# A change to a kernel

A Trainium2 kernel in Tile. Each change is traced through the code before it is run; then its result is given, and at the end why.

## The inputs

From the reference program:

~~~python
D_MODEL = 1024
BATCH = 1
SEQ = 512
DEPTH = 1
CHUNK = 64
Q_BLOCK = 128
EPS = 1e-6
D_FF = 2816
A_HEADS = 8
A_HEAD_DIM = 64
A_Q_W = A_HEADS * A_HEAD_DIM
IDX_HEADS = 8
IDX_DIM = 64
TOPK_MAX = 256
B_HEADS = 8
QK_NOPE = 64
QK_ROPE = 32
V_DIM = 64
Q_LORA = 384
KV_LORA = 256
B_V_W = B_HEADS * V_DIM
ROPE_THETA = 10000.0
NUM_BUCKETS = 32
MAX_DISTANCE = 128
IN_SIZES = (A_Q_W, A_HEAD_DIM, A_HEAD_DIM, IDX_HEADS * IDX_DIM, IDX_DIM, IDX_HEADS,
            Q_LORA, KV_LORA, QK_ROPE, 2 * D_MODEL)
IN_COLS = sum(IN_SIZES)
N_ADA = 9
kernel_name = "hybrid_dsa_mla_macaron_block"
_drawn_inputs = setup_inputs
def setup_inputs(seed: int = 0) -> dict:
    key = jax.random.key(seed)
    ks = jax.random.split(key, 32)
    f32 = jnp.float32
    def nrm(k, shape, fan_in, mult=1.0):
        return jax.random.normal(k, shape, f32) * (mult * fan_in ** -0.5)
    def gain(k, shape):
        return 1.0 + 0.05 * jax.random.normal(k, shape, f32)
    x = jax.random.normal(ks[0], (BATCH, SEQ, D_MODEL), f32)
    c = jax.random.normal(ks[1], (BATCH, D_MODEL), f32)
    start = jax.random.randint(ks[2], (BATCH, 1), 0, 4096, dtype=jnp.int32)
    positions = start + jnp.arange(SEQ, dtype=jnp.int32)[None, :]
    L = DEPTH
    return {
        "x": x,
        "c": c,
        "positions": positions,
        "w_ada": nrm(ks[3], (L, D_MODEL, N_ADA * D_MODEL), D_MODEL, 0.5),
        "b_ada": 0.02 * jax.random.normal(ks[4], (L, N_ADA * D_MODEL), f32),
        "g_ffn1": gain(ks[5], (L, D_MODEL)),
        "w_ffn1_in": nrm(ks[6], (L, D_MODEL, 2 * D_FF), D_MODEL),
        "w_ffn1_down": nrm(ks[7], (L, D_FF, D_MODEL), D_FF),
        "g_mix": gain(ks[8], (L, D_MODEL)),
        "w_in": nrm(ks[9], (L, D_MODEL, IN_COLS), D_MODEL),
        "g_cq": gain(ks[10], (L, Q_LORA)),
        "w_uq": nrm(ks[11], (L, Q_LORA, B_HEADS * (QK_NOPE + QK_ROPE)), Q_LORA),
        "g_ckv": gain(ks[12], (L, KV_LORA)),
        "w_uk": nrm(ks[13], (L, KV_LORA, B_HEADS * QK_NOPE), KV_LORA),
        "w_uv": nrm(ks[14], (L, KV_LORA, B_HEADS * V_DIM), KV_LORA),
        "rel_bias": 0.5 * jax.random.normal(ks[15], (NUM_BUCKETS, A_HEADS), f32),
        "w_o_a": nrm(ks[16], (L, A_Q_W, D_MODEL), A_Q_W),
        "w_o_b": nrm(ks[17], (L, B_V_W, D_MODEL), B_V_W),
        "w_out": nrm(ks[18], (L, D_MODEL, D_MODEL), D_MODEL),
        "g_ffn2": gain(ks[19], (L, D_MODEL)),
        "w_ffn2_in": nrm(ks[20], (L, D_MODEL, 2 * D_FF), D_MODEL),
        "w_ffn2_down": nrm(ks[21], (L, D_FF, D_MODEL), D_FF),
        "g_final": gain(ks[22], (D_MODEL,)),
    }
def setup_inputs(seed=0):
    import zlib
    import numpy as np
    out = dict(_drawn_inputs(seed))
    spreads = {}
    factors = {'b_ada': 3.915,
     'g_ffn1': 6.529,
     'g_mix': 8.0,
     'g_cq': 8.0,
     'w_uq': 3.235,
     'g_ckv': 8.0,
     'w_uk': 3.659,
     'rel_bias': 4.91,
     'g_ffn2': 7.391}
    for name, (base, spread) in spreads.items():
        noise = np.random.default_rng([zlib.crc32(name.encode()), seed]).standard_normal(out[name].shape)
        drawn = base * np.exp(spread * noise) if base else spread * noise
        out[name] = __import__('jax').numpy.asarray(drawn.astype(out[name].dtype))
    for name, factor in factors.items():
        out[name] = (out[name] * factor).astype(out[name].dtype)
    return out
~~~

## The kernel

This version passes the check below. Parts that the changes do not touch are left out, as marked.

~~~python
import contextlib
import math
import numpy as np
import concourse.bass as bass
from concourse import mybir
from concourse.masks import make_identity
F32 = mybir.dt.float32
F32R = mybir.dt.float32r
BF16 = mybir.dt.bfloat16
I32 = mybir.dt.int32
AF = mybir.ActivationFunctionType
ALU = mybir.AluOpType
AX = mybir.AxisListType
P = 128
S = 512
D = 1024
KD = D // P
FF = 2816
NP_FF = FF // P
THIRDS = ((0, 8), (8, 15), (15, 22))
FIRST = 3
NH = 8
NEG = -1e30
EPS = 1e-6
TOPK = 128
LATER = 10 ** 6
ALL = slice(0, S)
HALVES = (slice(0, S // 2), slice(S // 2, S))
SPLIT = 3
URGENT = 2
EARLY = 2
POOL_K = range(1, KD)
POS_AT, T5_0, T5_N, ADA_N = 1, 8, 40, 41
SLOTS = {1: 74, 2: 13}
CAPS = {"x": 8, "h": 16, "hid": 20, "sg": 2, "mt0": 2, "mt256": 2, "nrm": 5, "wst": 3, "whi": 5, "wlo": 5, "ust": 2, "uhi": 2, "ulo": 2, "ada": 3, "junk": 1,
        "sc": 2, "t5m": 8, "t5o": 2, "t5i": 2, "t5d": 1, "t5w": 3, "thr": 2, "posf": 1, "ang": 2, "rope": 2,
        "qi": 8, "ki": 2, "ka": 2, "v": 2, "kr": 2, "qa": 8, "lat": 5, "cq": 10, "vb": 8, "score": 3, "mask": 3,
        "m8": 2, "widx": 1, "rl": 3, "gl": 2, "pair": 8, "pe": 4, "pA": 6, "pTA": 4, "bias": 3, "pB": 6, "pTB": 4,
        "oa": 8, "ob": 8, "gate": 4, "y": 16, "out": 4}
N_BANKS = 8
GATES = (8, 2, 2, 2, 2)
TINY = {"norm": 16, "sc": 1, "top": 4, "mla": 9, "dsa": 9}
BANK_CAPS = {"mm": 6, "rn": 2, "t5": 1, "ix": 2, "mg": 2, "uk": 2, "sa": 2, "sb": 2, "tpa": 1, "tpb": 1, "ava": 1, "avb": 1}
T5_BUCKETS = [15, 14, 13, 12, 11, 10, 9, 8, 7, 6, 5, 4, 3, 2, 1, 0,
              17, 18, 19, 20, 21, 22, 23, 24, 25, 26, 27, 28, 29, 30, 31]
T5_FROM = [-3.0e38, -90, -63, -45, -31, -22, -15, -11, -7, -6, -5, -4, -3, -2, -1, 0,
           1, 2, 3, 4, 5, 6, 7, 8, 12, 16, 23, 32, 46, 64, 91, 3.0e38]
V_BADA, V_G1, V_GM, V_G2, V_GF, V_GCQ, V_GCKV = 0, 72, 80, 88, 96, 104, 107
C_THR, C_FREQ, C_SGN, C_T5S, C_T5W, V_C, V_END = 109, 110, 111, 112, 113, 241, 257
def _mt(w):
    k, m = w.shape
    return w.reshape(k // P, P, m // P, P).transpose(2, 1, 0, 3)
def _prep(inp):
    a = {}
    f = lambda n: np.asarray(inp[n])[0]
    a["xT"] = f("x").T.reshape(KD, P, S)
    a["c"] = np.asarray(inp["c"])
    pos = np.asarray(inp["positions"]).astype(np.int32)
    a["posq"] = np.repeat(pos.reshape(P, 4).T, 32, axis=0)
    a["posk"] = pos.reshape(1, S)
    w = f("w_ada")
    a["w_ada"] = w.T.reshape(72, P, D)
    a["w_ada0"] = np.stack([_mt(w[:, j * P:(j + 1) * P])[0] for k in range(EARLY) for j in (KD + k, k)]).reshape(-1, P, D)
    col = lambda v: np.asarray(v).reshape(-1, P).T
    for n in (1, 2):
        w = _mt(f(f"w_ffn{n}_in"))
        first = np.stack([w[i + NP_FF * j] for i in range(FIRST) for j in (0, 1)])
        a[f"w{n}a"] = first.transpose(2, 1, 0, 3).reshape(KD, P, FIRST * 2 * P)
        a[f"w{n}b"] = np.stack([w[:NP_FF], w[NP_FF:]], axis=1)[FIRST:].reshape(-1, 2, P, KD * P)
        wd = f(f"w_ffn{n}_down").reshape(NP_FF, P, KD, P).transpose(2, 1, 0, 3)
        for t, (lo, hi) in enumerate(THIRDS):
            a[f"w{n}d{t}"] = wd[:, :, lo:hi].reshape(KD, P, (hi - lo) * P)
    w = f("w_in")
    o = np.cumsum([0, 512, 64, 64, 512, 64, 8, 384, 256, 32, 2048])
    qa, ka, va, qi, ki, wi, cq, ckv, kr, gt = (w[:, o[i]:o[i + 1]] for i in range(10))
    a["wia"] = np.concatenate([qi, ki, ka, va, kr, wi], axis=1).reshape(KD, P, 744)
    a["wib"] = _mt(np.concatenate([qa, cq, ckv, gt], axis=1)).reshape(-1, P, KD * P)
    uq = f("w_uq").reshape(384, NH, 96)
    nope = uq[:, :, :64].reshape(384, 512)
    pe = uq[:, :, 64:].reshape(384, 256)
    sw = np.concatenate([uq[:, :, 80:], uq[:, :, 64:80]], axis=2).reshape(384, 256)
    a["wuq"] = _mt(np.concatenate([nope, pe, sw], axis=1)).reshape(8, P, 384)
    a["wuk"] = _mt(f("w_uk")).reshape(4, P, 256)
    a["wuv"] = f("w_uv").reshape(2, P, 512).transpose(1, 0, 2).reshape(P, 1024)
    a["woa"] = _mt(f("w_o_a")).reshape(KD, P, 512)
    a["wob"] = _mt(f("w_o_b")).reshape(KD, P, 512)
    a["wout"] = _mt(f("w_out")).reshape(KD, P, D)
    rb = np.asarray(inp["rel_bias"])
    step = np.zeros((4, 4, 32, 4, NH), rb.dtype)
    for q in range(4):
        step[0, q, :31, q] = step[2, q, :31, q] = rb[T5_BUCKETS]
        step[1, q, 1:31, q] = step[3, q, 1:31, q] = rb[T5_BUCKETS[:-1]]
        step[3, q, 0, q] = rb[T5_BUCKETS[-1]]
    con = np.zeros((P, 4), np.float32)
    p = np.arange(P)
    con[:, 0] = np.array(T5_FROM, np.float32)[p % 32]
    freqs = np.float32(10000.0) ** (np.float32(-2) * np.arange(16, dtype=np.float32) / np.float32(32))
    con[:, 1] = freqs[p % 16]
    con[:, 2] = np.where(p % 32 < 16, -1.0, 1.0)
    con[:, 3] = np.where(p % 32 == 0, 1.0, -1.0)
    a["vecs"] = np.concatenate(
        [col(f("b_ada")), col(f("g_ffn1")), col(f("g_mix")), col(f("g_ffn2")),
         col(inp["g_final"]), col(f("g_cq")), col(f("g_ckv")), con,
         step.reshape(4, P, 32).transpose(1, 0, 2).reshape(P, P),
         np.repeat(col(np.asarray(inp["c"])[0]), 2, axis=1)], axis=1)
    return {k: np.ascontiguousarray(v) for k, v in a.items()}
UNIT = 512
BANK = 0
DSIZE = {F32: 4, F32R: 4, I32: 4, BF16: 2}
class View:
    def __init__(self, buf, chain, p, off, dims, dt):
        self.buf, self.chain, self.p, self.off, self.dims, self.dt = buf, chain, p, off, dims, dt
    def __getitem__(self, idx):
        idx = idx if isinstance(idx, tuple) else (idx,)
# ... lines 115 to 118 left out
        i0 = idx[0]
        if isinstance(i0, slice):
            a, b, _ = i0.indices(p[1] - p[0])
            p = (p[0] + a, p[0] + b)
        else:
            p = (p[0] + i0, p[0] + i0 + 1)
        for n, (st, size) in enumerate(self.dims):
            i = idx[n + 1] if n + 1 < len(idx) else slice(None)
            if isinstance(i, slice):
                a, b, c = i.indices(size)
                off += a * st
# ... lines 130 to 133 left out
    def rearrange(self, pat, **kw):
        dims = None
        if self.dims is not None and len(self.dims) == 1 and pat.startswith("p ("):
            (st, size), j = self.dims[0], next(iter(kw.values()))
            dims = [(st * (size // j), j), (st, size // j)]
        return View(self.buf, self.chain + [("rearrange", pat, kw)], self.p, self.off, dims, self.dt)
    def bitcast(self, dt):
        return View(self.buf, self.chain + [("bitcast", dt)], self.p, self.off, self.dims, dt)
    @property
    def n(self):
        return math.prod(s for _, s in self.dims)
    def box(self):
        if self.dims is None:
            return 0, 1 << 30, 0, 1 << 30
        return (*self.p, self.off, self.off + sum(st * (s - 1) for st, s in self.dims) + 1)
    def real(self):
        ap = self.buf.base()
        for kind, *a in self.chain:
            if kind == "get":
                ap = ap[a[0]]
            elif kind == "bitcast":
                ap = ap.bitcast(a[0])
            else:
                ap = ap.rearrange(a[0], **a[1])
        return ap
class Buf(View):
    def __init__(self, name, shape, dt, tag, fixed=None):
        dims, st = [], 1
        for d in reversed(shape[1:]):
            dims.insert(0, (st, d))
            st *= d
        super().__init__(self, [], (0, shape[0]), 0, dims, dt)
        self.name, self.shape, self.tag, self.fixed = name, shape, tag, fixed
        self.units = -(-st * DSIZE[dt] // (4 * UNIT)) if fixed is None else 0
        self.writes, self.reads, self.left, self.slot, self.where = [], [], 0, None, None
        self.freed, self.queued, self.group = 0.0, False, []
    def base(self):
        return self.slot if self.fixed is None else self.fixed
# ... lines 172 to 174 left out
def _overlap(a, b):
    return a[0] < b[1] and b[0] < a[1] and a[2] < b[3] and b[2] < a[3]
def _covers(a, b):
    return a[0] <= b[0] and a[1] >= b[1] and a[2] <= b[2] and a[3] >= b[3]
class Engine:
    def __init__(self, plan, name, nc_engine):
        self.plan, self.name, self.nc_engine = plan, name, nc_engine
    def __getattr__(self, fn):
        return lambda *a, **k: self.plan.record(self.name, self.nc_engine, fn, a, k)
class Plan:
    AHEAD, SHARE = 120.0, 0.7
    LAT = {"pe": 200.0, "act": 135.0, "dve": 130.0, "pool": 100.0, "dma": 910.0}
    LAT_TO = {("pe", "pe"): 0.0, ("act", "pe"): 165.0, ("dve", "pe"): 256.0, ("dve", "pool"): 155.0,
              ("act", "dma"): 70.0, ("dve", "dma"): 70.0, ("pe", "dma"): 70.0, ("dma", "pe"): 1000.0}
    def __init__(self, nc):
        self.ops, self.prio, self.wait, self.urgent = [], 0, None, ()
        self.tensor, self.scalar = Engine(self, "pe", nc.tensor), Engine(self, "act", nc.scalar)
        self.vector, self.gpsimd = Engine(self, "dve", nc.vector), Engine(self, "pool", nc.gpsimd)
        self.sync = Engine(self, "sp", nc.sync)
    @contextlib.contextmanager
    def after(self, op):
        self.wait = op
        yield
        self.wait = None
    def record(self, eng, nc_engine, fn, args, kw):
# ... lines 200 to 209 left out
        op.prio, self.prio, op.urgent = self.prio, self.prio + 1, self.urgent and eng in self.urgent
# ... lines 211 to 237 left out
        if eng == "pe":
            self.last_pe = op
        if self.wait and op.eng == "dma":
            deps[id(self.wait)] = self.wait
        op.bufs = list(bufs.values())
# ... lines 243 to 257 left out
        small = any(v.n == 1 and v.buf is not ins[0].buf for v in ins[1:])
# ... lines 259 to 270 left out
    def order(self):
# ... lines 272 to 288 left out
        while len(done) < len(self.ops):
# ... lines 290 to 335 left out
            for u in op.users:
                u.left -= 1
                lat = self.LAT_TO.get((e, u.eng), self.LAT[e])
                u.ready = max(u.ready, op.end + lat)
                if not u.left:
                    ready[u.eng].append(u)
        return sorted(done, key=lambda o: o.start)
    def slot_time(self, b, tags, head, live):
        if tags[b.tag][head[b.tag]] is not b:
            return 1e18
        if len(live[b.tag]) >= (CAPS.get(b.tag) or BANK_CAPS[b.tag]):
            return 1e18
        return min((t for c in self.classes(b) for t, i in self.free[c]), default=1e18)
    @staticmethod
    def classes(b):
        return (BANK,) if b.tag in BANK_CAPS else [c for c in SLOTS if c >= b.units]
    def take(self, b, live, s):
        for c in self.classes(b):
            now = [f for f in self.free[c] if f[0] <= s]
            if now:
                f = min(now)
                self.free[c].remove(f)
                b.where = (c, f[1])
                live[b.tag].append(b)
                return
    def give(self, b, live):
        self.free[b.where[0]].append((b.freed, b.where[1]))
        live[b.tag].remove(b)
    def issue(self, cp, pp):
        banks = [pp.tile([P, S], F32, name=f"bank{i}") for i in range(N_BANKS)]
        real = lambda v: v.real() if isinstance(v, View) else v
        for op in self.order():
            for b in op.allocs:
                if b.slot is None:
                    c, i = b.where
                    b.slot = banks[i] if c == BANK else cp.tile(list(b.shape), b.dt, name=b.name, tag=f"slot{c}_{i}", bufs=1)
            op.fn(*[real(v) for v in op.args], **{k: real(v) for k, v in op.kw.items()})
class Block:
    def __init__(self, tc, nc, A, out):
        self.tc, self.real_nc, self.A, self.out = tc, nc, A, out
        self.nc = Plan(nc)
    def g(self, name, dt=F32, shape=(P, S), tag=None):
        return Buf(name, tuple(shape), dt, tag)
    def small(self, kind, n=4):
        ring = self.tiny.setdefault(kind, [[], 0])
        if len(ring[0]) < TINY[kind]:
            name = f"tiny_{kind}{len(ring[0])}"
            ring[0].append(Buf(name, (P, 16), F32, None, self.cp.tile([P, 16], F32, name=name)))
        ring[1] += 1
        return ring[0][(ring[1] - 1) % TINY[kind]][:, 0:n]
    def bank(self, name, tag):
        return Buf(name, (P, S), F32, tag)
    @contextlib.contextmanager
    def later(self):
        self.nc.prio += LATER
        yield
        self.nc.prio -= LATER
    @contextlib.contextmanager
    def urgent(self, *engines):
        self.nc.urgent = engines or ("act", "dve", "pe")
        yield
        self.nc.urgent = ()
    def split(self, hi, lo, src):
        self.nc.scalar.copy(hi, src)
        self.nc.vector.tensor_tensor(lo, src, hi.bitcast(F32), op=ALU.subtract)
    def weights(self, src, name, n=D, tag="w"):
        w = D if tag == "w" else S
        st = self.g(f"ws_{name}", shape=(P, w), tag=tag + "st")
        hi = self.g(f"wh_{name}", F32R, shape=(P, w), tag=tag + "hi")
        lo = self.g(f"wl_{name}", F32R, shape=(P, w), tag=tag + "lo")
        self.nc.sync.dma_start(st[:, :n], src)
        self.split(hi[:, :n], lo[:, :n], st[:, :n])
        return hi, lo
    def mm3(self, ps, wh, wl, xh, xl, start, stop, hh=True):
        mm = self.nc.tensor.matmul
        if hh:
            mm(ps, wh, xh, start=start, stop=False)
        mm(ps, wh, xl, start=False, stop=False)
        mm(ps, wl, xh, start=False, stop=stop)
    def proj(self, w, x, nk, name, tag, cols=ALL):
        hi, lo = w
        ps = self.bank(name, tag)
        for k in range(nk):
            c = slice(k * P, (k + 1) * P)
            self.mm3(ps[:, cols], hi[:, c], lo[:, c], x[k][0][:, cols], x[k][1][:, cols], k == 0, k == nk - 1)
        return ps
    def squares(self, norm, t, cols=ALL):
        nc = self.nc
        n = norm["n"] = norm["n"] + 1
        if n == 1:
            norm["acc"] = self.g(f"acc_{norm['name']}", tag="nrm")
            nc.scalar.activation(norm["acc"], t, AF.Square)
            return
        sq = self.g(f"sq_{norm['name']}{n}", tag="nrm")
        nc.scalar.activation(sq[:, cols], t[:, cols], AF.Square)
        nc.vector.tensor_tensor(norm["acc"][:, cols], norm["acc"][:, cols], sq[:, cols], op=ALU.add)
    def rms(self, norm, cols=ALL):
        nc = self.nc
        name = f"{norm['name']}_{cols.start}"
        j0, j1 = cols.start // P, cols.stop // P
        ms = self.bank(f"ms_{name}", "rn")
        for j in range(j0, j1):
            nc.tensor.matmul(ms[:, 2 * j:2 * j + 2], norm["acc"][:, j * P:(j + 1) * P], self.ones_n[norm["dim"]],
                             start=True, stop=True)
        v, y, t = (self.small("norm", j1 - j0) for c in "vyt")
        h = self.small("norm", j1 - j0).bitcast(I32)
        V = nc.vector
        V.tensor_scalar(v, ms[:, 2 * j0:2 * j1:2], EPS, None, op0=ALU.add)
        V.tensor_scalar(h, v.bitcast(I32), 1, None, op0=ALU.logical_shift_right)
        V.tensor_scalar(y.bitcast(I32), h, -1, 0x5f3759df, op0=ALU.mult, op1=ALU.add)
        for _ in range(3):
            V.tensor_tensor(t, y, y, op=ALU.mult)
            V.scalar_tensor_tensor(t, t, -0.5, v, op0=ALU.mult, op1=ALU.mult)
            V.scalar_tensor_tensor(y, t, 1.5, y, op0=ALU.add, op1=ALU.mult)
        dg = self.g(f"dg_{name}", tag="nrm")
        for j in range(j0, j1):
            V.tensor_scalar(dg[:, j * P:(j + 1) * P], self.ident, y[:, j - j0:j - j0 + 1], None, op0=ALU.mult)
        r = self.bank(f"r_{name}", "rn")
        nc.tensor.matmul(r[:, cols], self.ones, dg[:, cols], start=True, stop=True)
        return r
    def norm(self, dim, name):
        return {"dim": dim, "name": name, "n": 0}
    def rms_of(self, tiles, dim, name):
        norm = self.norm(dim, name)
        for t in tiles:
            self.squares(norm, t)
        return self.rms(norm)
    def residual(self, name, tile, weights):
        norm = self.norm(D, name)
        for d in range(KD - SPLIT):
            tile(d, weights(d), ALL)
            self.squares(norm, self.x[d])
        w = [weights(d) for d in range(KD - SPLIT, KD)]
        r = []
        for cols in HALVES:
            for d in range(KD - SPLIT, KD):
                with self.urgent("act", "dve"):
                    tile(d, w[d - KD + SPLIT], cols)
                    self.squares(norm, self.x[d], cols)
            with self.urgent():
                r.append((cols, self.rms(norm, cols)))
        return r
    def modulated(self, h, x, r, a, sh, cols, pool):
        nc = self.nc
        hi, lo = (t[:, cols] for t in h)
        t = self.g(f"m{h[0].name}_{cols.start}", shape=(P, cols.stop - cols.start), tag=f"mt{cols.start}")
        nc.vector.scalar_tensor_tensor(t, x[:, cols], a, r[:, cols], op0=ALU.mult, op1=ALU.mult)
        nc.scalar.activation(hi, t, AF.Identity, bias=sh)
        if pool:
            nc.gpsimd.tensor_scalar(t, t, sh, None, op0=ALU.add)
            nc.gpsimd.tensor_tensor(lo, t, hi.bitcast(F32), op=ALU.subtract)
        else:
            nc.vector.scalar_tensor_tensor(lo, t, sh, hi.bitcast(F32), op0=ALU.add, op1=ALU.subtract)
    def first_group(self, name, site, r, src, n, widths, before=None):
        first = [self.bank(f"{name}_{m}", "mm") for m in range(len(widths))]
        h = []
        for k in range(KD):
            wh, wl = self.weights(src[k], f"{name}{k}", n)
            if before:
                before(k)
            a = self.a[:, site * 8 + k:site * 8 + k + 1]
            sh = self.mod[:, site * 24 + k:site * 24 + k + 1]
            h.append(tuple(self.g(f"{name}{c}{k}", F32R, tag="h") for c in "hl"))
            if k == 0 and len(r) > 1:
                self.nc.gpsimd.memset(h[0][0][:, HALVES[1]].bitcast(F32), 0.0)
            for cols, rr in r:
                with self.urgent() if k < URGENT else contextlib.nullcontext():
                    self.modulated(h[k], self.x[k], rr, a, sh, cols, site == 0 and k in POOL_K)
                for m, w in enumerate(widths):
                    c = slice(m * P, m * P + w)
                    start = k == 0 and cols.start == 0
                    if start:
                        self.nc.tensor.matmul(first[m][:w], wh[:, c], h[0][0], start=True, stop=False)
                    self.mm3(first[m][:w, cols], wh[:, c], wl[:, c], h[k][0][:, cols], h[k][1][:, cols],
                             False, k == KD - 1 and cols.stop == S, not start)
        return first, h
    def ada(self, j):
        w = self.g(f"ada{j}", shape=(P, D), tag="ada")
        self.nc.sync.dma_start(w, self.A["w_ada"][j])
        junk = self.g(f"junk{j}", BF16, shape=(P, D), tag="junk")
        self.nc.vector.tensor_tensor_reduce(
            out=junk, in0=w, in1=self.sc, scale=1.0, scalar=self.vecs[:, V_BADA + j:V_BADA + j + 1],
            op0=ALU.mult, op1=ALU.add, accum_out=self.mod[:, j:j + 1])
    def ada_early(self, i, j):
        nc = self.nc
        w = self.g(f"ada{j}", shape=(P, D), tag="ada")
        nc.sync.dma_start(w, self.A["w_ada0"][i])
        ps = self.bank(f"ada{j}p", "t5")
        for k in range(KD):
            nc.tensor.matmul(ps[:, 0:2], w[:, k * P:(k + 1) * P], self.scc[:, 2 * k:2 * k + 2], start=k == 0,
                             stop=k == KD - 1)
        nc.vector.tensor_tensor(self.mod[:, j:j + 1], ps[:, 0:1], self.vecs[:, V_BADA + j:V_BADA + j + 1], op=ALU.add)
    def gain(self, n, g0, k0, k1):
        self.nc.vector.scalar_tensor_tensor(
            self.a[:, n * 8 + k0:n * 8 + k1], self.mod[:, 24 * n + 8 + k0:24 * n + 8 + k1], 1.0,
            self.vecs[:, g0 + k0:g0 + k1], op0=ALU.add, op1=ALU.mult)
    def t5_setup(self):
        nc = self.nc
        V = nc.vector
        pi = self.g("posi", I32, shape=(P, P), tag="t5i")
        pk = self.g("posk", I32, shape=(1, S), tag="t5i")
        nc.sync.dma_start(pk, self.A["posk"])
        nc.sync.dma_start(pi, self.A["posq"])
        con = lambda c: self.vecs[:, c:c + 1]
        d = self.g("t5d", shape=(P, 64), tag="t5d")
        w = self.vecs[:, C_T5W:C_T5W + P]
        V.tensor_tensor(d[:, 0:32], w[:, 0:32], w[:, 32:64], op=ALU.subtract)
        V.scalar_tensor_tensor(d[:, 32:64], w[:, 96:128], con(C_T5S), w[:, 64:96], op0=ALU.mult, op1=ALU.add)
        V.tensor_scalar(d[:, 32:64], d[:, 32:64], 0.5, None, op0=ALU.mult)
        self.t5 = [self.g(f"t5w{i}", BF16, shape=(P, 64), tag="t5w") for i in range(3)]
        for i in range(3):
            V.tensor_copy(self.t5[i], d)
            if i < 2:
                V.tensor_tensor(d, d, self.t5[i], op=ALU.subtract)
        self.thr = self.g("thr", shape=(P, P), tag="thr")
        self.thn = self.g("thn", shape=(P, P), tag="thr")
        V.tensor_scalar(self.thr, pi, con(C_THR), None, op0=ALU.add)
        V.tensor_scalar(self.thn, self.thr, -1.0, 0.5, op0=ALU.mult, op1=ALU.add)
        self.posf = self.g("posf", tag="posf")
        V.tensor_copy(self.posf[0:1], pk)
        ps = self.bank("posp", "t5")
        nc.tensor.matmul(ps, self.ones[0:1, :], self.posf[0:1], start=True, stop=True)
        V.tensor_copy(self.posf, ps)
    def t5_rows(self, it):
        nc = self.nc
        b, n = it // 8, P * (it // 8 + 1)
        ms = [self.g(f"t5m{it}_{e}", BF16, shape=(P, 2, S), tag="t5m") for e in range(2)]
        for j in range(4):
            c = slice(4 * it + j, 4 * it + j + 1)
            m = ms[j % 2][:, j // 2, :n]
            if j % 2:
                nc.scalar.activation(m, self.posf[:, :n], AF.Sign, bias=self.thn[:, c])
            else:
                nc.vector.tensor_scalar(m, self.posf[:, :n], self.thr[:, c], None, op0=ALU.is_ge)
        ps = self.bank(f"t5p{it}", "t5")
        for i in range(3):
            for j in range(4):
                w = self.t5[i][:, 32 * (j % 2):32 * (j % 2) + 32]
                nc.tensor.matmul(ps[32 * j:32 * j + 32, :n], w, ms[j % 2][:, j // 2, :n], start=i == 0, stop=i == 2)
        o = self.g(f"t5o{it}", tag="t5o")
        nc.scalar.copy(o[:, :n], ps[:, :n])
        nc.sync.dma_start(self.bias_d[b][(it % 8) * P:(it % 8 + 1) * P, :], o[:, :n])
    def rope_tables(self):
        nc = self.nc
        V = nc.vector
        ang = self.g("ang", tag="ang")
        k = self.g("angk", tag="ang")
        V.tensor_scalar(ang, self.posf, self.vecs[:, C_FREQ:C_FREQ + 1], None, op0=ALU.mult)
        magic = float(1.5 * 2 ** 23)
        c1 = float(np.float32(6.28125))
        c2 = float(np.round((2 * math.pi - c1) * 2 ** 20) / 2 ** 20)
        c3 = float(np.float32(2 * math.pi - c1 - c2))
        for s in (1024.0, 1.0):
            V.tensor_scalar(k, ang, 1.0 / (2 * math.pi * s), magic, op0=ALU.mult, op1=ALU.add)
            V.tensor_scalar(k, k, -magic, None, op0=ALU.add)
            for c in (c1, c2, c3):
                V.scalar_tensor_tensor(ang, k, -c * s, ang, op0=ALU.mult, op1=ALU.add)
        V.tensor_scalar(ang, ang, 3.1415925, -3.1415925, op0=ALU.min, op1=ALU.max)
        self.sin, self.cos = self.g("sin", tag="rope"), self.g("cos", tag="rope")
        nc.scalar.activation(self.sin, ang, AF.Sin)
        nc.scalar.activation(k, ang, AF.Abs)
        V.tensor_scalar(k, k, -1.0, math.pi / 2, op0=ALU.mult, op1=ALU.add)
        nc.scalar.activation(self.cos, k, AF.Sin)
        V.tensor_scalar(self.sin, self.sin, self.vecs[:, C_SGN:C_SGN + 1], None, op0=ALU.mult)
    def swiglu(self, n, site, r, before_group=None, fill=None, after_group=None):
        nc, A = self.nc, self.A
        first, h = self.first_group(f"f{n}", site, r, A[f"w{n}a"], 2 * FIRST * P, [P] * (2 * FIRST), before_group)
        if after_group:
            after_group()
        hid = [None] * NP_FF
        def gated(i, pg, pu):
            sg = self.g(f"sg{n}_{i}", tag="sg")
            nc.scalar.activation(sg, pg, AF.Silu)
            nc.vector.tensor_tensor(sg, sg, pu, op=ALU.mult)
            hi, lo = self.g(f"hh{n}_{i}", F32R, tag="hid"), self.g(f"hl{n}_{i}", F32R, tag="hid")
            self.split(hi, lo, sg)
            hid[i] = (hi, lo)
        for i in range(FIRST):
            gated(i, first[2 * i], first[2 * i + 1])
        for t, (i0, i1) in enumerate(THIRDS):
            for i in range(max(i0, FIRST), i1):
                wg = self.weights(A[f"w{n}b"][i - FIRST, 0], f"{n}g{i}")
                pg = self.proj(wg, h, KD, f"pg{n}_{i}", "mm")
                wu = self.weights(A[f"w{n}b"][i - FIRST, 1], f"{n}u{i}")
                pu = self.proj(wu, h, KD, f"pu{n}_{i}", "mm")
                gated(i, pg, pu)
                if fill:
                    fill()
            def weights(d):
                return self.weights(A[f"w{n}d{t}"][d], f"{n}d{t}_{d}", (i1 - i0) * P)
            def tile(d, w, cols=ALL):
                ps = self.proj(w, hid[i0:i1], i1 - i0, f"pd{n}_{t}{d}_{cols.start}", "mm", cols)
                gt = self.gt[:, site * 8 + d:site * 8 + d + 1]
                x = self.x[d][:, cols]
                nc.vector.scalar_tensor_tensor(x, ps[:, cols], gt, x, op0=ALU.mult, op1=ALU.add)
                if fill and cols.start == 0:
                    fill()
            if t < 2:
                for d in range(KD):
                    tile(d, weights(d))
        return self.residual(f"n{n + n // 2}", tile, weights)
    def stacked(self, q, base, src, swap, scale=1.0):
        nc = self.nc
        rows = src[base:base + 64]
        h, l = (q[64:128], q[0:64]) if swap else (q[0:64], q[64:128])
        nc.scalar.mul(h, rows, scale)
        nc.vector.scalar_tensor_tensor(l, rows, scale, h.bitcast(F32), op0=ALU.mult, op1=ALU.subtract)
    def doubled(self, name, base, src, tag):
        nc = self.nc
        kh, kl = self.g(f"{name}h", F32R, tag=tag), self.g(f"{name}l", F32R, tag=tag)
        rows = src[base:base + 64]
        ob = 64 - base
        nc.scalar.copy(kh[base:base + 64], rows)
        nc.vector.tensor_copy(kh[ob:ob + 64], kh[base:base + 64].bitcast(F32))
        nc.vector.tensor_tensor(kl[base:base + 64], rows, kh[base:base + 64].bitcast(F32), op=ALU.subtract)
        nc.scalar.copy(kl[ob:ob + 64], kl[base:base + 64].bitcast(F32))
        return kh, kl
    def mixing(self, r):
        nc, A = self.nc, self.A
        V = nc.vector
        widths = [P] * 5 + [104]
        first, h = self.first_group("hm", 1, r, A["wia"], 744, widths)
# ... lines 658 to 685 left out
        R = slice(64, 96)
# ... lines 687 to 711 left out
        def in_tile(m, tag="mm"):
            return self.proj(self.weights(A["wib"][m], f"ib{m}"), h, KD, f"ib{m}", tag)
# ... lines 714 to 725 left out
        def gate(m):
            t = self.g(f"gl{m}", tag="gl")
            nc.scalar.copy(t, in_tile(9 + m, "mg"))
            state["gate"] = nc.sync.dma_start(self.gate_d[m], t)
        def top_k(b):
            n = P * (b + 1)
            sc = scores[b]
            for i in range(TOPK // 8):
                m8 = self.small("top", 8)
                V.max(m8, sc[:, :n])
                V.match_replace(out=sc[:, :n], in_to_replace=m8, in_values=sc[:, :n], imm_value=-3.0e38)
            mk = self.g(f"mask{b}", BF16, shape=(P, n), tag="mask")
            V.tensor_scalar(mk[:, :n], sc[:, :n], -2.0e38, NEG, op0=ALU.is_gt, op1=ALU.mult)
            masks.append(mk)
        def latent(tiles, n, gcol, name):
            r = self.rms_of(tiles, n, name)
            o = []
            for k, x in enumerate(tiles):
                V.scalar_tensor_tensor(x, x, self.vecs[:, gcol + k:gcol + k + 1], r, op0=ALU.mult, op1=ALU.mult)
                hi, lo = self.g(f"{name}h{k}", F32R, tag="cq"), self.g(f"{name}l{k}", F32R, tag="cq")
                self.split(hi, lo, x)
                o.append((hi, lo))
            return o
# ... lines 749 to 764 left out
        def uq(m):
            return self.proj(self.weights(A["wuq"][m], f"uq{m}", 384, "u"), cq, 3, f"uq{m}", "uk")
        def rotary(grp):
            pe, sw = uq(4 + grp), uq(6 + grp)
            t = self.g(f"pe{grp}", tag="rl")
            u = self.g(f"pu{grp}", tag="rl")
            V.tensor_tensor(t, pe, self.cos, op=ALU.mult)
            V.tensor_tensor(u, sw, self.sin, op=ALU.mult)
            V.tensor_tensor(t, t, u, op=ALU.add)
            hi, lo = self.g(f"peh{grp}", F32R, tag="pe"), self.g(f"pel{grp}", F32R, tag="pe")
            self.split(hi, lo, t)
            return hi, lo
# ... lines 777 to 797 left out
        def mla_scores(hd, qh, ql, kh, kl):
            K = slice(0, 96)
# ... lines 800 to 896 left out
        def mla_first(hd):
            if hd % 4 == 0:
                state["pe"] = rotary(hd // 4)
            if hd % 2 == 0:
                heads.extend(mla_pair(hd // 2, state["pe"]))
            return mla_scores(hd, *heads[hd])
        def dsa_next(item):
            if state["prev"]:
                dsa_values(*state["prev"])
            state["prev"] = (*item, dsa_scores(*item)) if item else None
# ... lines 907 to 940 left out
        for d in range(KD):
            self.x[d] = self.g(f"x2_{d}", tag="x")
        def tile(d, w, cols):
            ps = self.proj(w, y, KD, f"out{d}_{cols.start}", "mm", cols)
            x = self.x[d]
            if cols.start == 0:
                with nc.after(state["last"]):
                    nc.sync.dma_start(x, self.x_d[d])
            V.scalar_tensor_tensor(x[:, cols], ps[:, cols], self.gt[:, 8 + d:9 + d], x[:, cols],
                                   op0=ALU.mult, op1=ALU.add)
        return self.residual("n2", tile, lambda d: self.weights(A["wout"][d], f"out{d}"))
    def split_rows(self, hi, lo, ps, rows):
        self.nc.scalar.copy(hi[0:64], ps[rows])
        self.nc.vector.tensor_tensor(lo[0:64], ps[rows], hi[0:64].bitcast(F32), op=ALU.subtract)
    def run(self):
        tc, nc, A = self.tc, self.nc, self.A
        with (
            tc.tile_pool(name="sb", bufs=1) as cp,
            tc.tile_pool(name="ps", bufs=1, space=bass.MemoryType.PSUM) as pp,
            tc.tile_pool(name="dr", bufs=1, space=bass.MemoryType.DRAM) as dram,
            tc.manual_schedule(),
        ):
            def c(name, shape, dt=F32):
                return Buf(name, shape, dt, None, cp.tile(list(shape), dt, name=name))
            def d(name, shape):
                return Buf(name, shape, F32, None, dram.tile(list(shape), F32, name=name))
            ident = cp.tile([P, P], F32, name="ident")
            make_identity(self.real_nc, ident)
            self.ident = Buf("ident", (P, P), F32, None, ident)
            self.vecs = c("vecs", (P, V_END))
            self.identb = c("identb", (P, P), BF16)
            self.ones = c("ones", (P, P))
            self.cmask = c("cmask", (P, P), BF16)
            self.mod, self.a, self.gt = c("mod", (P, 72)), c("a", (P, 24)), c("gt", (P, 24))
            self.ones_n = {n: c(f"ones{n}", (P, 2)) for n in (D, 384, 256)}
            self.tiny, self.cp = {}, cp
            self.gate_d = [d(f"g_d{k}", (P, S)) for k in range(2 * KD)]
            self.x_d = [d(f"x_d{k}", (P, S)) for k in range(KD)]
            self.bias_d = [d(f"bias{b}", (P * NH, P * (b + 1))) for b in range(4)]
            r = self.first_block()
            r = self.mixing(r)
            r = self.swiglu(2, 2, r)
            for cols, rr in r:
                for k in range(KD):
                    o = self.g(f"o{k}_{cols.start}", shape=(P, S // 2), tag="out")
                    nc.vector.scalar_tensor_tensor(o, self.x[k][:, cols], self.vecs[:, V_GF + k:V_GF + k + 1],
                                                   rr[:, cols], op0=ALU.mult, op1=ALU.mult)
                    nc.sync.dma_start(self.out[k][:, cols], o)
            nc.issue(cp, pp)
    def first_block(self):
        nc, A = self.nc, self.A
        nc.vector.memset(self.ones, 1.0)
        warm = self.small("norm")
        nc.scalar.activation(warm, self.ones[:, 0:4], AF.Silu)
        nc.sync.dma_start(self.vecs, A["vecs"])
        row = self.g("c", shape=(1, D), tag="sc")
        nc.sync.dma_start(row, A["c"])
        self.scc = self.small("sc", 16)
        nc.scalar.activation(self.scc, self.vecs[:, V_C:V_END], AF.Silu)
        self.x = [self.g(f"x{k}", tag="x") for k in range(KD)]
        for k in range(KD):
            if k == POS_AT:
                self.t5_setup()
            nc.sync.dma_start(self.x[k], A["xT"][k])
        nc.vector.tensor_copy(self.identb, self.ident)
        for n, t in self.ones_n.items():
            nc.vector.memset(t, 1.0 / n)
        nc.vector.memset(self.cmask, 0.0)
        nc.vector.memset(self.cmask[0:64, 64:128], NEG)
        with self.urgent():
            r = [(ALL, self.rms_of(self.x, D, "n0"))]
        if POS_AT == KD:
            self.t5_setup()
        def first_ada(k):
            if k == EARLY - 1:
                self.sc = self.g("sc", shape=(P, D), tag="sc")
                for i in range(2):
                    ps = self.bank(f"sc{i}", "t5")
                    c = slice(i * S, (i + 1) * S)
                    nc.tensor.matmul(ps, self.ones[0:1, :], row[:, c], start=True, stop=True)
                    nc.scalar.activation(self.sc[:, c], ps, AF.Silu)
            for i, j in enumerate((8 + k, k)):
                if k < EARLY:
                    self.ada_early(2 * k + i, j)
                else:
                    self.ada(j)
            self.gain(0, V_G1, k, k + 1)
        todo = [16 + i for i in range(56)]
        rows = list(range(32))
        state = {"n": 0}
        def fill():
            state["n"] += 1
            n = state["n"]
            with nc.after(nc.last_pe):
                while todo and 56 - len(todo) < max(min(2 * n, 8), 56 * n / ADA_N):
                    j = todo.pop(0)
                    self.ada(j)
                    s = j // 24
                    if j % 24 == 23:
                        nc.vector.tensor_scalar(self.gt[:, 8 * s:8 * s + 8], self.mod[:, j - 7:j + 1],
                                                1.0 if s == 1 else 0.5, None, op0=ALU.mult)
                    if j % 24 == 15:
                        self.gain(s, (V_G1, V_GM, V_G2)[s], 0, 8)
            while rows and 32 - len(rows) < T5_0 + (32 - T5_0) * n / T5_N:
                self.t5_rows(rows.pop(0))
        def bias():
            for it in range(T5_0):
                self.t5_rows(rows.pop(0))
        r = self.swiglu(1, 0, r, first_ada, fill, bias)
        assert not todo and not rows
        with self.later():
            self.rope_tables()
        return r
def kernel(**inputs):
    import concourse.bacc as _bacc
    import concourse.tile as _tile
    from concourse.bass_utils import run_bass_kernel_spmd as _run
    nc = _bacc.Bacc("TRN2", target_bir_lowering=False, num_devices=1)
    prep = _prep(inputs)
    arrays, A = {}, {}
    for name, a in prep.items():
        arrays[f"in_{name}_dram"] = a
        A[name] = nc.dram_tensor(f"in_{name}_dram", a.shape, mybir.dt.from_np(a.dtype), kind="ExternalInput").ap()
    out = nc.dram_tensor("out_0_dram", (KD, P, S), F32, kind="ExternalOutput").ap()
    with _tile.TileContext(nc) as tc:
        Block(tc, nc, A, out).run()
    r = _run(nc, [arrays], core_ids=[0])
    got = r.results[0]["out_0_dram"]
    return np.ascontiguousarray(got.reshape(D, S).T)[None]
~~~

## The check

Each version is built for the chip and then run in the instruction-level simulator with its race detector on. The run must end, and the outputs must be finite and agree with the reference within bounds. A version can fail by a data race, a semaphore race, a deadlock, NaN or inf, wrong values, a read of memory that it has not written, or a refusal by the build. The simulator fills memory that was never written with NaN and refuses most reads of bytes that still belong to an earlier tile. Tile gives a tile its slot at its first write; tiles of one tag take their slots in the order in which the code first writes them, while other ready work may be reordered; a deadlock over slots is found when the kernel is built. The race detector takes semaphore waits and drains, with what follows from them, as order. Queue order serves between TensorE's matmuls and transposes, except in the row-tile case below; on another engine it does not order a compute instruction's write after an earlier compute instruction's read, whatever the distance. It also counts as data races, when nothing orders them, two engines on one PSUM bank and 32-partition quadrant, reads included; two matmuls from different row tiles of one tiling mode into one bank and quadrant; and two Pool instructions in which different Q7 cores both read or both write the same 16 partitions, the cores being counted from each operand's start partition. A wait on an engine's compute instruction covers its earlier compute instructions. Most reads of SBUF or PSUM bytes last written under another tensor's name are refused, padding included.

## Change 1, to the kernel above

~~~diff
--- before.py
+++ after.py
@@ -28,8 +28,6 @@
 HALVES = (slice(0, S // 2), slice(S // 2, S))
 SPLIT = 3
 URGENT = 2
-EARLY = 2
-POOL_K = range(1, KD)
 POS_AT, T5_0, T5_N, ADA_N = 1, 8, 40, 41
 SLOTS = {1: 74, 2: 13}
 CAPS = {"x": 8, "h": 16, "hid": 20, "sg": 2, "mt0": 2, "mt256": 2, "nrm": 5, "wst": 3, "whi": 5, "wlo": 5, "ust": 2, "uhi": 2, "ulo": 2, "ada": 3, "junk": 1,
@@ -39,14 +37,14 @@
         "oa": 8, "ob": 8, "gate": 4, "y": 16, "out": 4}
 N_BANKS = 8
 GATES = (8, 2, 2, 2, 2)
-TINY = {"norm": 16, "sc": 1, "top": 4, "mla": 9, "dsa": 9}
+TINY = {"norm": 16, "top": 4, "mla": 9, "dsa": 9}
 BANK_CAPS = {"mm": 6, "rn": 2, "t5": 1, "ix": 2, "mg": 2, "uk": 2, "sa": 2, "sb": 2, "tpa": 1, "tpb": 1, "ava": 1, "avb": 1}
 T5_BUCKETS = [15, 14, 13, 12, 11, 10, 9, 8, 7, 6, 5, 4, 3, 2, 1, 0,
               17, 18, 19, 20, 21, 22, 23, 24, 25, 26, 27, 28, 29, 30, 31]
 T5_FROM = [-3.0e38, -90, -63, -45, -31, -22, -15, -11, -7, -6, -5, -4, -3, -2, -1, 0,
            1, 2, 3, 4, 5, 6, 7, 8, 12, 16, 23, 32, 46, 64, 91, 3.0e38]
 V_BADA, V_G1, V_GM, V_G2, V_GF, V_GCQ, V_GCKV = 0, 72, 80, 88, 96, 104, 107
-C_THR, C_FREQ, C_SGN, C_T5S, C_T5W, V_C, V_END = 109, 110, 111, 112, 113, 241, 257
+C_THR, C_FREQ, C_SGN, C_T5S, C_T5W, V_END = 109, 110, 111, 112, 113, 241
 def _mt(w):
     k, m = w.shape
     return w.reshape(k // P, P, m // P, P).transpose(2, 1, 0, 3)
@@ -58,9 +56,7 @@
     pos = np.asarray(inp["positions"]).astype(np.int32)
     a["posq"] = np.repeat(pos.reshape(P, 4).T, 32, axis=0)
     a["posk"] = pos.reshape(1, S)
-    w = f("w_ada")
-    a["w_ada"] = w.T.reshape(72, P, D)
-    a["w_ada0"] = np.stack([_mt(w[:, j * P:(j + 1) * P])[0] for k in range(EARLY) for j in (KD + k, k)]).reshape(-1, P, D)
+    a["w_ada"] = f("w_ada").T.reshape(72, P, D)
     col = lambda v: np.asarray(v).reshape(-1, P).T
     for n in (1, 2):
         w = _mt(f(f"w_ffn{n}_in"))
@@ -101,8 +97,7 @@
     a["vecs"] = np.concatenate(
         [col(f("b_ada")), col(f("g_ffn1")), col(f("g_mix")), col(f("g_ffn2")),
          col(inp["g_final"]), col(f("g_cq")), col(f("g_ckv")), con,
-         step.reshape(4, P, 32).transpose(1, 0, 2).reshape(P, P),
-         np.repeat(col(np.asarray(inp["c"])[0]), 2, axis=1)], axis=1)
+         step.reshape(4, P, 32).transpose(1, 0, 2).reshape(P, P)], axis=1)
     return {k: np.ascontiguousarray(v) for k, v in a.items()}
 UNIT = 512
 BANK = 0
@@ -380,7 +375,7 @@
         ring = self.tiny.setdefault(kind, [[], 0])
         if len(ring[0]) < TINY[kind]:
             name = f"tiny_{kind}{len(ring[0])}"
-            ring[0].append(Buf(name, (P, 16), F32, None, self.cp.tile([P, 16], F32, name=name)))
+            ring[0].append(Buf(name, (P, 8), F32, None, self.cp.tile([P, 16], F32, name=name)))
         ring[1] += 1
         return ring[0][(ring[1] - 1) % TINY[kind]][:, 0:n]
     def bank(self, name, tag):
@@ -419,12 +414,13 @@
             c = slice(k * P, (k + 1) * P)
             self.mm3(ps[:, cols], hi[:, c], lo[:, c], x[k][0][:, cols], x[k][1][:, cols], k == 0, k == nk - 1)
         return ps
-    def squares(self, norm, t, cols=ALL):
+    def squares(self, norm, t, cols=ALL, first=False):
         nc = self.nc
         n = norm["n"] = norm["n"] + 1
         if n == 1:
             norm["acc"] = self.g(f"acc_{norm['name']}", tag="nrm")
-            nc.scalar.activation(norm["acc"], t, AF.Square)
+        if n == 1 or first:
+            nc.scalar.activation(norm["acc"][:, cols], t[:, cols], AF.Square)
             return
         sq = self.g(f"sq_{norm['name']}{n}", tag="nrm")
         nc.scalar.activation(sq[:, cols], t[:, cols], AF.Square)
@@ -475,22 +471,18 @@
             with self.urgent():
                 r.append((cols, self.rms(norm, cols)))
         return r
-    def modulated(self, h, x, r, a, sh, cols, pool):
+    def modulated(self, h, x, r, a, sh, cols):
         nc = self.nc
         hi, lo = (t[:, cols] for t in h)
         t = self.g(f"m{h[0].name}_{cols.start}", shape=(P, cols.stop - cols.start), tag=f"mt{cols.start}")
         nc.vector.scalar_tensor_tensor(t, x[:, cols], a, r[:, cols], op0=ALU.mult, op1=ALU.mult)
         nc.scalar.activation(hi, t, AF.Identity, bias=sh)
-        if pool:
-            nc.gpsimd.tensor_scalar(t, t, sh, None, op0=ALU.add)
-            nc.gpsimd.tensor_tensor(lo, t, hi.bitcast(F32), op=ALU.subtract)
-        else:
-            nc.vector.scalar_tensor_tensor(lo, t, sh, hi.bitcast(F32), op0=ALU.add, op1=ALU.subtract)
-    def first_group(self, name, site, r, src, n, widths, before=None):
+        nc.vector.scalar_tensor_tensor(lo, t, sh, hi.bitcast(F32), op0=ALU.add, op1=ALU.subtract)
+    def first_group(self, name, site, r, src, n, widths, before=None, w0=None):
         first = [self.bank(f"{name}_{m}", "mm") for m in range(len(widths))]
         h = []
         for k in range(KD):
-            wh, wl = self.weights(src[k], f"{name}{k}", n)
+            wh, wl = w0 if w0 and not k else self.weights(src[k], f"{name}{k}", n)
             if before:
                 before(k)
             a = self.a[:, site * 8 + k:site * 8 + k + 1]
@@ -500,7 +492,7 @@
                 self.nc.gpsimd.memset(h[0][0][:, HALVES[1]].bitcast(F32), 0.0)
             for cols, rr in r:
                 with self.urgent() if k < URGENT else contextlib.nullcontext():
-                    self.modulated(h[k], self.x[k], rr, a, sh, cols, site == 0 and k in POOL_K)
+                    self.modulated(h[k], self.x[k], rr, a, sh, cols)
                 for m, w in enumerate(widths):
                     c = slice(m * P, m * P + w)
                     start = k == 0 and cols.start == 0
@@ -516,15 +508,6 @@
         self.nc.vector.tensor_tensor_reduce(
             out=junk, in0=w, in1=self.sc, scale=1.0, scalar=self.vecs[:, V_BADA + j:V_BADA + j + 1],
             op0=ALU.mult, op1=ALU.add, accum_out=self.mod[:, j:j + 1])
-    def ada_early(self, i, j):
-        nc = self.nc
-        w = self.g(f"ada{j}", shape=(P, D), tag="ada")
-        nc.sync.dma_start(w, self.A["w_ada0"][i])
-        ps = self.bank(f"ada{j}p", "t5")
-        for k in range(KD):
-            nc.tensor.matmul(ps[:, 0:2], w[:, k * P:(k + 1) * P], self.scc[:, 2 * k:2 * k + 2], start=k == 0,
-                             stop=k == KD - 1)
-        nc.vector.tensor_tensor(self.mod[:, j:j + 1], ps[:, 0:1], self.vecs[:, V_BADA + j:V_BADA + j + 1], op=ALU.add)
     def gain(self, n, g0, k0, k1):
         self.nc.vector.scalar_tensor_tensor(
             self.a[:, n * 8 + k0:n * 8 + k1], self.mod[:, 24 * n + 8 + k0:24 * n + 8 + k1], 1.0,
@@ -597,9 +580,10 @@
         V.tensor_scalar(k, k, -1.0, math.pi / 2, op0=ALU.mult, op1=ALU.add)
         nc.scalar.activation(self.cos, k, AF.Sin)
         V.tensor_scalar(self.sin, self.sin, self.vecs[:, C_SGN:C_SGN + 1], None, op0=ALU.mult)
-    def swiglu(self, n, site, r, before_group=None, fill=None, after_group=None):
+    def swiglu(self, n, site, r, before_group=None, w0=None, fill=None, after_group=None):
         nc, A = self.nc, self.A
-        first, h = self.first_group(f"f{n}", site, r, A[f"w{n}a"], 2 * FIRST * P, [P] * (2 * FIRST), before_group)
+        first, h = self.first_group(f"f{n}", site, r, A[f"w{n}a"], 2 * FIRST * P, [P] * (2 * FIRST),
+                                    before_group, w0)
         if after_group:
             after_group()
         hid = [None] * NP_FF
@@ -995,35 +979,36 @@
         nc.sync.dma_start(self.vecs, A["vecs"])
         row = self.g("c", shape=(1, D), tag="sc")
         nc.sync.dma_start(row, A["c"])
-        self.scc = self.small("sc", 16)
-        nc.scalar.activation(self.scc, self.vecs[:, V_C:V_END], AF.Silu)
-        self.x = [self.g(f"x{k}", tag="x") for k in range(KD)]
-        for k in range(KD):
-            if k == POS_AT:
-                self.t5_setup()
-            nc.sync.dma_start(self.x[k], A["xT"][k])
         nc.vector.tensor_copy(self.identb, self.ident)
         for n, t in self.ones_n.items():
             nc.vector.memset(t, 1.0 / n)
         nc.vector.memset(self.cmask, 0.0)
         nc.vector.memset(self.cmask[0:64, 64:128], NEG)
-        with self.urgent():
-            r = [(ALL, self.rms_of(self.x, D, "n0"))]
-        if POS_AT == KD:
-            self.t5_setup()
+        self.sc = self.g("sc", shape=(P, D), tag="sc")
+        for i in range(2):
+            ps = self.bank(f"sc{i}", "t5")
+            c = slice(i * S, (i + 1) * S)
+            nc.tensor.matmul(ps, self.ones[0:1, :], row[:, c], start=True, stop=True)
+            nc.scalar.activation(self.sc[:, c], ps, AF.Silu)
+        self.x = [self.g(f"x{k}", tag="x") for k in range(KD)]
+        norm = self.norm(D, "n0")
+        r = []
+        for h, cols in enumerate(HALVES):
+            for k in range(KD):
+                if h * KD + k == POS_AT:
+                    self.t5_setup()
+                nc.sync.dma_start(self.x[k][:, cols], A["xT"][k][:, cols])
+                with self.urgent():
+                    self.squares(norm, self.x[k], cols, k == 0)
+            with self.urgent():
+                r.append((cols, self.rms(norm, cols)))
+            if h == 0:
+                first = self.weights(A["w1a"][0], "f10", 2 * FIRST * P)
+                self.ada(8)
         def first_ada(k):
-            if k == EARLY - 1:
-                self.sc = self.g("sc", shape=(P, D), tag="sc")
-                for i in range(2):
-                    ps = self.bank(f"sc{i}", "t5")
-                    c = slice(i * S, (i + 1) * S)
-                    nc.tensor.matmul(ps, self.ones[0:1, :], row[:, c], start=True, stop=True)
-                    nc.scalar.activation(self.sc[:, c], ps, AF.Silu)
-            for i, j in enumerate((8 + k, k)):
-                if k < EARLY:
-                    self.ada_early(2 * k + i, j)
-                else:
-                    self.ada(j)
+            if k:
+                self.ada(8 + k)
+            self.ada(k)
             self.gain(0, V_G1, k, k + 1)
         todo = [16 + i for i in range(56)]
         rows = list(range(32))
@@ -1046,7 +1031,7 @@
         def bias():
             for it in range(T5_0):
                 self.t5_rows(rows.pop(0))
-        r = self.swiglu(1, 0, r, first_ada, fill, bias)
+        r = self.swiglu(1, 0, r, first_ada, first, fill, bias)
         assert not todo and not rows
         with self.later():
             self.rope_tables()
~~~

### Trace

**Step 1. Hunks in order.**
- Constants: `EARLY`, `POOL_K`, `V_C` and the tiny ring `"sc"` go; `V_END` becomes 241.
- `_prep`: `w_ada0` and the doubled `c` columns of `vecs` go.
- `small`: the `Buf` is (P, 8) over a [P, 16] tile.
- `squares`: gains `first`; the initial Square writes only `cols` of `acc`.
- `modulated`: the Pool branch goes.
- `first_group`, `swiglu`: gain `w0`, a ready weight pair for k = 0.
- `ada_early` goes.
- `first_block`: `sc` is built early (banks `sc0`, `sc1`, tag t5), x is loaded and normed in two halves, `f10` and `ada(8)` are recorded between the halves, and `first_ada` skips `8+k` for k = 0.
- The call becomes `self.swiglu(1, 0, r, first_ada, first, fill, bias)`.

**Step 2. Columns of vecs.** The widths are 72 + 8·4 = 104, then 3 (g_cq) = 107, 2 (g_ckv) = 109, `con` 4 = 113, step 128 = 241. `V_END` is 241 and the tile is (P, 241), so the DMA shapes agree. The printed readers reach at most `V_C_T5W` + P, that is 113 + 128 = 241. Their only reader past that was `scc`, which is removed.

**Step 3. Tiny tiles.** Is any request wider than 8? Printed callers ask for 4 or j1−j0 (norm) and 8 (top). The 16-wide caller was `self.small("sc", 16)`, deleted. Callers for mla and dsa lie in lines left out, so their widths cannot be seen. The physical tile is still 16 columns.

**Step 4. squares by halves.** h = 0, k = 0: n = 1, `acc` is made, columns 0:256 get x0². k = 1..7: `sq_n0_2` style tiles with n = 2..8 are written and added on 0:256. h = 1, k = 0: n = 9, `first` is True, so columns 256:512 of the same `acc` are written rather than added to. Without that flag the add would read unwritten columns; `if n == 1 or first` closes it. k = 1..7 gives n = 10..16, added on 256:512. The other callers use `cols=ALL` at n = 1, which writes the whole `acc` as before.

**Step 5. rms by halves.** cols 0:256: j = 0, 1; matmuls read `acc[:, 0:128]` and `[128:256]`, written. `ms` columns 0:2 and 2:4 are written, and 0:4:2 is read. cols 256:512: j = 2, 3; `ms` 4:8 is written and 4:8:2 read. `dg` is written at exactly those blocks and `r[:, cols]` reads `dg[:, cols]`. Each read lies in what was written under that name. `modulated` reads only `r[:, cols]` of the matching pair.

**Step 6. x and its DMAs.** `self.x[k][:, cols]` from `A["xT"][k][:, cols]` is [128, 256] on both sides. Square on half 0 touches no byte of half 1's DMA. Later full-width readers of x follow both writes. `h * KD + k == POS_AT` holds once, at h = 0, k = 1, so `t5_setup` runs exactly once.

**Step 7. First matmul group with two halves.** Site 0 now has `len(r) == 2`. k = 0, first half: Pool zeroes `h[0][0][:, 256:512]`, ACT writes 0:256, then a full-width matmul with start=True covers 512 columns. It clears and sets the bank's bits everywhere, leaving zeros in the second half. `mm3` with hh False adds the two cross terms on 0:256. Second half: start is False and hh True, so three products add onto zeros. Could ACT's write of the second half of hi overtake the full-width read? That is the same tile, so Tile's access history orders it after all six start matmuls. k = 7, second half: `stop` is True. No term is counted twice or lost.

**Step 8. modulated on VectorE.** `scalar_tensor_tensor(lo, t, sh, hi...)` has two SBUF inputs and a scalar, all starting at partition 0, so the quadrant hang described by the Trainium skill's "VectorE: DVE Perf Modes" page does not apply. (t + sh) − hi is the residue that Pool computed. `t` is 256 wide and `mt0`/`mt256` both exist in CAPS.

**Step 9. Adaptive columns.** `ada(8)` runs in `first_block`. k = 0 adds `ada(0)`, then the gain reads mod columns 8 and 0-side data for k = 0. k = 1: 9 and 1. k = 7: 15 and 7. Together these are 0..15, and `todo` covers 16..71, so all 72 columns are written. `ada` reads `self.sc`, both halves of which are filled from `sc0` and `sc1` before the first `ada` in record order. The matmul there reads `ones` (memset above) and `row` (DMA above).

**Step 10. w0.** `first = self.weights(A["w1a"][0], "f10", 768)`; `w1a[0]` is [128, 768]. `w0 if w0 and not k else ...` uses the pair at k = 0 only, so `f10` is loaded once. The positional order matches `before_group, w0, fill, after_group`; `swiglu(2, 2, r)` leaves w0 None.

**Step 11. Banks.** Can 6 mm + 2 rn + 1 t5 jam 8 banks? The t5 order is sc0, sc1, posp, then rows. No first-group matmul can start before `mod`, hence before sc0 and sc1 are consumed. posp and the rows feed nothing in the first group. Suppose mm holds 6, `r_n0_0` one and t5 one: `ms_n0_256` needs a bank, and the t5 holder leaves after a copy that depends on no rn bank. ms is then freed by its one reader before `r_n0_256` is written. With mm 6 and both r, a t5 tile waits until modulation ends, and modulation needs no t5 bank. No cycle appears.

**Step 12. SBUF slots.** Tag nrm (cap 5) in code order: acc, seven sq, dg_0, seven sq, dg_256. dg_0 depends only on half 0, so it never blocks on the later sq. The two-unit slots (13): `row` ends after two matmuls and `sc` stays. ada tiles drain through VectorE with no dependence on r. `f10` stays until half 1 is normed; half 1 needs x, nrm and rn, none of them two-unit. `f11` onward share wst/whi/wlo caps 3/5/5, so demand exceeds 13, and which ready tile takes a freed slot is decided in `order`, partly left out. `ada8` and `ada0` precede `f11` in record order, so f10 can be consumed and return its slots.

**Step 13. Forecast.** Nothing found leads to a failure. The riskiest new access is the second half of `acc`, closed by `if n == 1 or first`. What is left is slot pressure in the unseen scheduler and unseen tiny widths. A pass is expected.

Verdict before the run: it passes the check (chance of passing: 89 in 100).

### Result

The version passed the check.

## Why change 1 passed

A near version read memory that it had not written, or went out of bounds:

~~~text
RuntimeError: Attempt to read data for sbuf tensor ones1024_77 (id: 14) accessed memory that's uninitialized
~~~

From that version to this one:

~~~diff
--- before.py
+++ after.py
@@ -980,4 +980,9 @@
         row = self.g("c", shape=(1, D), tag="sc")
         nc.sync.dma_start(row, A["c"])
+        nc.vector.tensor_copy(self.identb, self.ident)
+        for n, t in self.ones_n.items():
+            nc.vector.memset(t, 1.0 / n)
+        nc.vector.memset(self.cmask, 0.0)
+        nc.vector.memset(self.cmask[0:64, 64:128], NEG)
         self.sc = self.g("sc", shape=(P, D), tag="sc")
         for i in range(2):
@@ -999,9 +1004,4 @@
                 r.append((cols, self.rms(norm, cols)))
             if h == 0:
-                nc.vector.tensor_copy(self.identb, self.ident)
-                for n, t in self.ones_n.items():
-                    nc.vector.memset(t, 1.0 / n)
-                nc.vector.memset(self.cmask, 0.0)
-                nc.vector.memset(self.cmask[0:64, 64:128], NEG)
                 first = self.weights(A["w1a"][0], "f10", 2 * FIRST * P)
                 self.ada(8)
~~~

The first normalisation now comes in halves. For h = 0 `self.rms(norm, cols)` issues matmuls with `self.ones_n[norm["dim"]]` as an operand, here the constant for D = 1024, named `ones1024` by `c(f"ones{n}", (P, 2))`. The only printed writer is `nc.vector.memset(t, 1.0 / n)` in `first_block`. What keeps the version right is that this loop is recorded before the loop over HALVES, and so before either call of `rms`.

The near version had the same memsets under `if h == 0:`, after `r.append((cols, self.rms(norm, cols)))`. The first half's two matmuls (j = 0, 1) were therefore recorded before any write of the constant, and a write recorded later cannot feed them. The message names `ones1024_77` as uninitialized. It does not name the reader; of the printed readers, only the half-0 matmuls are recorded before the memset. The second half would have come after the memset.

In the kernel before the change the memsets likewise stood ahead of `self.rms_of(self.x, D, "n0")`.

The deciding rule, that a version can fail by a read of memory that it has not written, comes from the check and the message. That a read must follow its write in the code is read off `first_block`; the dependency lines of `record` are partly left out.

On a chip. No chip run of this version is shown, and a pass in the simulator leaves that open.

The trace in hindsight. The outcome was reached without testing the real risk. Step 5 follows `acc`, `ms` and `dg` through `rms` and says "Each read lies in what was written under that name", but never looks up the writer of `ones_n`, which the same matmul reads. Step 13 ranks the second half of `acc` riskiest; the near run failed on `ones1024`.

False: step 2, "`V_C_T5W`": the name is `C_T5W`. Step 4, "`sq_n0_2` style tiles": `f"sq_{norm['name']}{n}"` gives `sq_n02`. Step 9, "the gain reads mod columns 8 and 0-side data": for k = 0 it reads mod column 8 and vecs column 72, not mod column 0.

Steps 7, 11 and 12 rest partly on `record` and `order`, partly left out. The pass settles the slot and bank doubts for this build, and the tiny widths of step 3 in the simulator.

To carry over. When a change moves the first call of a helper earlier or splits it into parts, list every operand the helper reads, constants included, and check that each one's memset is recorded before the first part.
